# A change to a kernel

A Trainium2 kernel in Tile for eight cores. Each change is traced through the code before it is run; then its result is given, and at the end why.

## The inputs

From the reference program:

~~~python
D_MODEL = 1024
BATCH = 1
SEQ = 512
DEPTH = 1
D_MIX = D_MODEL
HEAD_DIM = 64
D_RWKV = D_MIX // 2
D_NSA = D_MIX - D_RWKV
RWKV_HEADS = D_RWKV // HEAD_DIM
NSA_Q_HEADS = D_NSA // HEAD_DIM
NSA_KV_HEADS = 2
NSA_GROUP = NSA_Q_HEADS // NSA_KV_HEADS
D_KV = NSA_KV_HEADS * HEAD_DIM
LORA_W = 64
LORA_A = 64
LORA_G = 128
RWKV_SIZES = (D_RWKV, D_RWKV, D_RWKV, LORA_W, LORA_A, LORA_G)
N_RWKV_COLS = sum(RWKV_SIZES)
CMP_BLOCK = 32
CMP_STRIDE = 16
CMP_HIDDEN = 256
SEL_BLOCK = 64
SEL_TOPK = 16
WINDOW = 512
Q_BLOCK = 128
NSA_SIZES = (D_NSA, D_KV, D_KV, D_KV, D_KV, D_KV, D_KV, 3 * NSA_Q_HEADS)
N_NSA_COLS = sum(NSA_SIZES)
N_IN = N_RWKV_COLS + N_NSA_COLS
D_FF = -(-8 * D_MODEL // (3 * 256)) * 256
NORM_EPS = 1e-6
GN_EPS = 64e-5
NEG = -1e30
BIG = 1e30
kernel_name = 'hybrid_rwkv7_nsa_block'
~~~

The reference program's inputs, by name, type and shape, before any split over the cores:

~~~text
x: bfloat16 [1, 512, 1024]
norm1_g: bfloat16 [1, 1024]
w_in: bfloat16 [1, 1024, 3096]
mu_shift: bfloat16 [1, 1792]
rwkv_w0: bfloat16 [1, 512]
rwkv_w2: bfloat16 [1, 64, 512]
rwkv_a0: bfloat16 [1, 512]
rwkv_a2: bfloat16 [1, 64, 512]
rwkv_g2: bfloat16 [1, 128, 512]
rwkv_k_k: bfloat16 [1, 512]
rwkv_k_a: bfloat16 [1, 512]
rwkv_r_k: bfloat16 [1, 8, 64]
rwkv_lnx_w: bfloat16 [1, 512]
rwkv_lnx_b: bfloat16 [1, 512]
nsa_pe_k: bfloat16 [1, 32, 64]
nsa_pe_v: bfloat16 [1, 32, 64]
nsa_cmp_k_w1: bfloat16 [1, 2048, 256]
nsa_cmp_k_w2: bfloat16 [1, 256, 64]
nsa_cmp_v_w1: bfloat16 [1, 2048, 256]
nsa_cmp_v_w2: bfloat16 [1, 256, 64]
w_out: bfloat16 [1, 1024, 1024]
norm2_g: bfloat16 [1, 1024]
ffn_w_gate: bfloat16 [1, 1024, 2816]
ffn_w_up: bfloat16 [1, 1024, 2816]
ffn_w_down: bfloat16 [1, 2816, 1024]
norm_f_g: bfloat16 [1024]
~~~

## The kernel

This version passes the check below. Parts that the changes do not touch are left out, as marked.

~~~python
import ml_dtypes
import numpy as np
import concourse.bass as bass
import concourse.tile as tile
from concourse import mybir
BF = mybir.dt.bfloat16
F32 = mybir.dt.float32
I32 = mybir.dt.int32
A = mybir.ActivationFunctionType
O = mybir.AluOpType
AX = mybir.AxisListType
GROUPS = [list(range(8))]
ALL = ("core_a", "core_b", "hbm")
NEG = -1e30
LW = -float(np.exp(-0.5))
def input_shard_spec():
    return {
        "rwkv_w0": (None, ALL),
        "rwkv_w2": (None, None, ALL),
        "rwkv_a0": (None, ALL),
        "rwkv_a2": (None, None, ALL),
        "rwkv_g2": (None, None, ALL),
        "rwkv_k_k": (None, ALL),
        "rwkv_k_a": (None, ALL),
        "rwkv_r_k": (None, ALL, None),
        "rwkv_lnx_w": (None, ALL),
        "rwkv_lnx_b": (None, ALL),
        "nsa_cmp_k_w1": (None, None, ("core_b", "hbm")),
        "nsa_cmp_v_w1": (None, None, ("core_b", "hbm")),
        "ffn_w_gate": (None, None, "hbm"),
        "ffn_w_up": (None, None, "hbm"),
        "ffn_w_down": (None, "hbm", None),
    }
K_ID, K_ID2, K_LA, K_L8, K_U8, K_O8, K_O16, K_O32, K_IND = 0, 128, 192, 320, 384, 448, 512, 576, 640
K_CM = 642
K_N = 707
def const_table():
# ... lines 38 to 51 left out
    t[:, K_CM + 64] = 1.0 / 64
    return t.astype(ml_dtypes.bfloat16)
def core_table():
    t = np.zeros((8, 128, 2), np.float32)
    for c in range(8):
        t[c, :, 0] = 2.0 ** -(c + 1.0)
        t[c, 64 * (c % 2) : 64 * (c % 2) + 64, 1] = 1.0
    return t
def kernel(tc, ins, outs):
    with (
        tc.sbuf_pool(name="w", bufs=1) as W,
        tc.sbuf_pool(name="cst", bufs=1) as C,
        tc.sbuf_pool(name="act", bufs=1) as P,
        tc.sbuf_pool(name="tmp", bufs=2) as R,
        tc.psum_pool(name="psr", bufs=5) as PA,
        tc.psum_pool(name="psn", bufs=2) as PB,
        tc.psum_pool(name="pso", bufs=1) as PO,
    ):
        k = Kern()
        k.tc, k.nc, k.ins, k.outs = tc, tc.nc, ins, outs
        k.W, k.C, k.P, k.R, k.PA, k.PB, k.PO = W, C, P, R, PA, PB, PO
        k.hall = P.tile([128, 8, 31], BF, name="hall")
        k.gall = P.tile([128, 8, 396], BF, name="gall")
        flat = k.gall[:].rearrange("p r c -> p (r c)")
        k.evn = flat[:, 0:1024].rearrange("p (r c) -> p r c", r=8)
        k.rx = [flat[:, 1024 + 512 * n : 1536 + 512 * n].rearrange("p (r c) -> p r c", r=8) for n in range(2)]
        k.evr = P.tile([128, 8, 128], BF, name="evr")[:]
        k.gsg = P.tile([128, 8, 64], BF, name="gsg")
        k.fat = P.tile([128, 8, 528], BF, name="fat")
        k.fa = [k.fat[:, :, 256 * n : 256 * n + 256] for n in range(2)]
        k.fs = k.fat[:, :, 512:520]
        k.xt = P.tile([128, 4, 1024], BF, name="xt")
        shared = [k.hall[:], k.gall[:], k.evr[:], k.gsg[:], k.fat[:]]
        with tc.collective(replica_groups=GROUPS, shared_outs=shared, sems=10) as cc:
            k.cc = cc
            k.run()
class Kern:
    def psa(self, name, shape=(128, 512), dt=F32):
        return self.PA.tile(list(shape), dt, tag="a", name=name)
    def psb(self, name, shape=(128, 512), dt=F32):
        return self.PB.tile(list(shape), dt, tag="b", name=name)
    def xv(self, c0, n):
        return self.xt[:].rearrange("p a b -> p (a b)")[:, c0 : c0 + n]
    def pso(self, name, shape=(128, 512), dt=F32):
        return self.PO.tile(list(shape), dt, tag="o", name=name)
    def run(self):
        nc = self.nc
        self.V, self.S, self.G, self.T = nc.vector, nc.scalar, nc.gpsimd, nc.tensor
        self.ldq = []
        self.loads()
        E = mybir.EngineType
        with self.tc.manual_schedule(engines={E.PE, E.DVE, E.Activation, E.Pool}):
            self.stage_a()
            self.inc_n = None
            rw, ns = self.rwkv(), self.nsa()
            done = False
            for n in rw:
                for _ in range(n or 0):
                    if not done:
                        done = next(ns, "end") == "end"
            for _ in ns:
                pass
            self.tail()
    def a2a(self, i, dst, src):
        return self.cc.remote_dma_broadcast_einops(dst, src, remote_sem=self.cc.sems[i], rearrange="R p S f -> S p R f")
    def gather(self, i, dst, src):
        return self.cc.remote_dma_broadcast_einops(dst, src, remote_sem=self.cc.sems[i], repeat="R p c -> S p R c")
    def wait(self, i, inc, dst):
        self.cc.wait_inc(self.cc.sems[i], inc, acquire=[dst])
    def loads(self):
        nc, ins, W, C, P = self.nc, self.ins, self.W, self.C, self.P
        V, S, G, T = self.V, self.S, self.G, self.T
        sy = nc.sync
        x, w_in, mu = ins["x"], ins["w_in"], ins["mu_shift"]
        wv = w_in[0].rearrange("(k p) c -> p k c", p=128)
        self.ones = C.tile([128, 512], BF, name="ones")
        V.memset(self.ones[:], 1.0)
        tl = C.tile([128, 1], F32, name="tl")
# ... lines 130 to 135 left out
        self.ct = C.tile([128, K_N], BF, name="ct")
        S.dma_start(out=self.ct[:], in_=ct[:, :])
        g1r = self.g1r = C.tile([8, 128], BF, name="g1r")
        S.dma_start(out=g1r[:], in_=ins["norm1_g"][0, :].rearrange("(k p) -> k p", p=128))
        rows = self.rows = C.tile([32, 128], BF, name="rows")
        V.memset(rows[:], 0.0)
        r3 = rows[:].rearrange("r (a b) -> r a b", a=2)
        lora2 = self.lora2 = W.tile([128, 2, 64], BF, name="lora2")
        pid_s = nc.sync.partition_id()
        self.pid_v = nc.vector.partition_id()
        self.wr = W.tile([128, 8, 3, 64], BF, name="wr")
        self.wl = W.tile([128, 8, 256], BF, name="wl")
        mrkv = mu[0, 0:1536].rearrange("(i h c) -> i h c", i=3, h=8)[:, bass.ds(pid_s, 1), :]
        sy.dma_start(out=r3[0:3], in_=mrkv.to_broadcast([3, 2, 64]))
        for i, nm in ((7, "rwkv_w0"), (8, "rwkv_a0"), (9, "rwkv_k_k"), (10, "rwkv_k_a")):
            sy.dma_start(out=r3[i : i + 1], in_=ins[nm][0:1, :].unsqueeze(1).to_broadcast([1, 2, 64]))
        self.ld(self.wl[:, :, 0:128], wv[:, :, 1536:1664])
        for i in (1, 0):
            self.ld(self.wr[:, :, i, :], wv[:, :, bass.ds(pid_s * 64 + 512 * i, 64)])
        self.pid_a = nc.scalar.partition_id()
        pid_g = self.pid_g = nc.gpsimd.partition_id()
        G.dma_start(out=r3[3:5], in_=mu[0, 1536:1664].rearrange("(i o c) -> i o c", i=2, o=1).to_broadcast([2, 2, 64]))
        for h in range(2):
            hs = slice(64 * h, 64 * h + 64)
            G.dma_start(out=lora2[hs, 0, :], in_=ins["rwkv_w2"][0])
        G.dma_start(out=r3[11:12], in_=ins["rwkv_r_k"][0, 0:1, :].unsqueeze(1).to_broadcast([1, 2, 64]))
        G.dma_start(out=rows[5:6, :], in_=mu[0:1, 1664:1792])
        G.dma_start(out=rows[16:24, :], in_=ins["norm2_g"][0, :].rearrange("(k p) -> k p", p=128))
        for h in range(2):
            hs = slice(64 * h, 64 * h + 64)
            G.dma_start(out=lora2[hs, 1, :], in_=ins["rwkv_a2"][0])
        self.core = C.tile([128, 2], F32, name="core")
        G.dma_start(out=self.core[:], in_=kt[bass.ds(pid_g, 1), :, :].rearrange("a p o -> (a p) o"))
        self.g2w = W.tile([128, 64], BF, name="g2w")
        G.dma_start(out=self.g2w[:], in_=ins["rwkv_g2"][0])
        self.per = C.tile([32, 128], BF, name="per")
        G.dma_start(out=self.per[:, 0:64], in_=ins["nsa_pe_k"][0])
        G.dma_start(out=self.per[:, 64:128], in_=ins["nsa_pe_v"][0])
        self.lnx = C.tile([128, 2, 64], BF, name="lnx")
        G.dma_start(out=self.lnx[:, 0], in_=ins["rwkv_lnx_w"][0, :].partition_broadcast(128))
        G.dma_start(out=self.lnx[:, 1], in_=ins["rwkv_lnx_b"][0, :].partition_broadcast(128))
        wn = self.wn = W.tile([128, 8, 516], BF, name="wn")
        gk = pid_s // 4
        for slot, src in enumerate((0, 1, 2, 4, 3, 5)):
            self.ld(wn[:, :, 64 + 64 * slot : 128 + 64 * slot], wv[:, :, bass.ds(gk * 64 + (2304 + 128 * src), 64)])
        self.ld(wn[:, :, 448:460], wv[:, :, bass.ds(gk * 12 + 3072, 12)])
        self.ld(self.wr[:, :, 2, :], wv[:, :, bass.ds(pid_s * 64 + 1024, 64)])
        self.ld(wn[:, :, 0:64], wv[:, :, bass.ds(pid_s * 64 + 1792, 64)])
        self.ld(self.wl[:, :, 128:256], wv[:, :, 1664:1792])
        w1 = self.w1 = W.tile([128, 32, 64], BF, name="w1")
        self.ld(w1[0:64], ins["nsa_cmp_k_w1"][0].rearrange("(l d) h -> d l h", d=64))
        self.ld(w1[64:128], ins["nsa_cmp_v_w1"][0].rearrange("(l d) h -> d l h", d=64))
        w2c = self.w2c = W.tile([128, 4, 64], BF, name="w2c")
        self.ld(w2c[0:64], ins["nsa_cmp_k_w2"][0].rearrange("(c p) d -> p c d", p=64))
        self.ld(w2c[64:128], ins["nsa_cmp_v_w2"][0].rearrange("(c p) d -> p c d", p=64))
        xres = self.xres = P.tile([128, 1024], BF, name="xres")
        xg = x[0].rearrange("(h c t) d -> h c t d", h=2, c=4)
        for h in range(2):
            self.ld(
                xres[64 * h : 64 * h + 64, :],
                xg[h, bass.ds(pid_s // 2, 1)].rearrange("a t d -> (a t) d"),
            )
        self.gf = C.tile([128, 2, 64], BF, name="gf")
        gfv = ins["norm_f_g"][:].rearrange("(n r f) -> n r f", n=2, r=8)
        for n in range(2):
            self.ld(self.gf[:, n, :], gfv[n, bass.ds(pid_s, 1), :].rearrange("a f -> (a f)").partition_broadcast(128))
        self.wo = W.tile([128, 8, 1024], BF, name="wo")
        wov = ins["w_out"][0].rearrange("(k p) c -> p k c", p=128)
        for k in (4, 5, 6, 7, 0, 1, 2, 3):
            self.ld(self.wo[:, k], wov[:, k])
        self.wg = W.tile([128, 8, 1408], BF, name="wg")
        self.wu = W.tile([128, 8, 1408], BF, name="wu")
        for k in range(8):
            for t, nm in ((self.wg, "ffn_w_gate"), (self.wu, "ffn_w_up")):
                self.ld(t[:, k], ins[nm][0, 128 * k : 128 * k + 128, :])
        self.rst = C.tile([128, 4, 64], F32, name="rst")
        V.memset(self.rst[:], 1.0)
        V.memset(self.rst[:, :, 0:1], 0.0)
        self.Pd = P.tile([128, 4, 66], F32, name="Pd")
        V.memset(self.Pd[:, :, 0:2], 1.0)
        self.ident = self.ct[:, K_ID : K_ID + 128]
        self.ident2 = self.ct[:, K_ID2 : K_ID2 + 64]
        self.ib = C.tile([128, 512], F32, name="ib")
        G.iota(self.ib[:], pattern=[[-1, 512]], base=384, channel_multiplier=1, allow_small_or_imprecise_dtypes=True)
        self.ic = C.tile([128, 4, 31], F32, name="ic")
        G.iota(self.ic[:], pattern=[[128, 4], [-16, 31]], base=-31, channel_multiplier=1, allow_small_or_imprecise_dtypes=True)
        self.anyok = C.tile([128, 4], F32, name="anyok")
# ... lines 223 to 229 left out
    WARM = 14
    DEPTH = 3
    def ld(self, out, in_, after=None):
        b = self.nc.sync.dma_start(out=out, in_=in_)
        q = self.ldq
        first = after or (q[-self.DEPTH] if len(q) >= self.DEPTH else None)
        if first is not None:
            self.tc.add_manual_dep(
                b.ins, first.name, mybir.DependencyInfo(mybir.DependencyClass.Sync, mybir.DependencyReason.DATA), reason="load pace"
            )
        q.append(b.ins)
    def load_down(self, after):
        W, sy = self.W, self.nc.sync
        wdv = self.ins["ffn_w_down"][0].rearrange("(k p) c -> p k c", p=128)
        parts = [(5, None), (4, "wn"), (2, "w1")]
        self.wd = []
        k0 = 0
        for i, (n, tag) in enumerate(parts):
            t = W.tile([128, n, 1024], BF, name=f"wd{i}", tag=tag or f"wd{i}")
            for q in range(n):
                self.ld(t[:, q], wdv[:, k0 + q, :], after if i == 0 and q < self.DEPTH else None)
                self.wd.append(t[:, q])
            k0 += n
    def act(self, out, in_, func, **kw):
        return self.S.activation(out, in_, func, **kw)
    def rsqrt_steps(self, dst, src, shape, name):
        V, R = self.V, self.R
        hx = R.tile(shape, F32, name=f"hx_{name}")
        t = R.tile(shape, F32, name=f"nt_{name}")
        y0 = R.tile(shape, I32, name=f"y0_{name}")
        y1 = R.tile(shape, F32, name=f"y1_{name}")
        V.tensor_scalar(y0[:], src.bitcast(I32), -0.5, 1597463007.0, O.mult, O.add)
        V.tensor_scalar(hx[:], src, -0.5, None, O.mult)
        y = y0[:].bitcast(F32)
        yield 0
        for d in (y1[:], dst):
            V.tensor_tensor(t[:], y, y, O.mult)
            yield 1
# ... lines 268 to 272 left out
    def rsqrt(self, *args):
        for _ in self.rsqrt_steps(*args):
            pass
    def rsqrt_cols(self, pairs):
        V, R = self.V, self.R
        n = len(pairs)
        def cols(nm, dt=F32):
            return [R.tile([128, 1], dt, name=f"{nm}_{i}") for i in range(n)]
        x, hx, y0, t, y1, y2 = cols("cx"), cols("chx"), cols("cy0", I32), cols("ct"), cols("cy1"), cols("cy2")
        for i, (a, b) in enumerate(pairs):
            if b is None:
                V.tensor_scalar(x[i][:], a, 1024e-6, None, O.add)
            else:
                V.tensor_scalar(x[i][:], a, b, 1024e-6, O.add, O.add)
        for i in range(n):
# ... lines 288 to 291 left out
        for d in (y1, y2):
# ... lines 293 to 296 left out
            y = [d[i][:] for i in range(n)]
        return y
    def stage_a(self):
        P, R, C = self.P, self.R, self.C
        V, S, G, T = self.V, self.S, self.G, self.T
        act = self.act
        uT = self.uT = self.fat
        V.memset(uT[:, :, 0:8], 0.0)
        wp = self.psb("warm")
        def warm(n):
            for _ in range(n):
                T.matmul(wp[:], self.ones[:, 0:128], self.ones[:], start=True, stop=True)
# ... lines 309 to 312 left out
        g1c = C.tile([128, 8], F32, name="g1c")
        xt = self.xt
        ssq = P.tile([128, 4], F32, name="ssq")
        ssx = P.tile([128, 1], F32, name="ssx")
        def sq_a(i, n, acc):
            j = R.tile([128, 1024], BF, name="junk", tag="sb0")
            act(j[:, 0:n], xt[:, i, 0:n], A.Square, accum_out=acc)
        def sq_v(i, n, acc):
            j = R.tile([128, 1024], BF, name="junk", tag="sb1")
            V.tensor_tensor_reduce(j[:, n:], xt[:, i, n:], xt[:, i, n:], 1.0, 0.0, O.mult, O.add, acc)
# ... lines 323 to 330 left out
        rstd = P.tile([128, 4], F32, name="rstd1")
        self.rsqrt(rstd[:], ssq[:], [128, 4], "n1")
        dgs = []
        for i in range(4):
            dg = P.tile([128, 128], BF, name=f"diag{i}")
            V.tensor_scalar(dg[:], self.ident, rstd[:, i : i + 1], None, O.mult)
            dgs.append(dg)
        for pr in range(2):
            for q in range(4):
                tp = self.psa("tp", (128, 2, 2, 128))
                for a in range(2):
                    for k in range(2):
                        kk = 2 * q + k
                        T.matmul(tp[:, k, a, :], xt[:, 2 * pr + a, 128 * kk : 128 * kk + 128], dgs[2 * pr + a][:], start=True, stop=True)
                cols = slice(8 + 256 * pr, 264 + 256 * pr)
                if q % 2 == 0:
                    V.tensor_tensor(
                        uT[:, 2 * q : 2 * q + 2, cols],
                        tp[:].rearrange("p k a t -> p k (a t)"),
                        g1c[:, 2 * q : 2 * q + 2].unsqueeze(2).to_broadcast([128, 2, 256]),
                        O.mult,
                    )
                else:
                    for k in range(2):
                        act(uT[:, 2 * q + k, cols], tp[:, k].rearrange("p a t -> p (a t)"), A.Copy, scale=g1c[:, 2 * q + k : 2 * q + k + 1])
        us = self.us = P.tile([128, 8, 128], BF, name="us")
        V.tensor_copy(us[:], uT[:, :, bass.ds((self.pid_v % 4) * 128 + 8, 128)])
        ug = self.ug = P.tile([128, 8, 65], BF, name="ug")
        V.tensor_copy(ug[:], uT[:, :, bass.ds(self.pid_v * 64 + 7, 65)])
        cp = self.psb("cp")
        T.matmul(cp[:, 0:32], self.rows[:], self.ident[0:32, 0:32], start=True, stop=True)
        cs = self.cs = C.tile([128, 32], F32, name="cs")
        V.tensor_copy(cs[:], cp[:, 0:32])
        om = self.om = C.tile([128, 12], F32, name="om")
        V.tensor_scalar(om[:], cs[:, 0:12], -1.0, 1.0, O.mult, O.add)
        hw = self.hw = C.tile([128, 4], F32, name="hw")
        V.tensor_scalar(hw[:], cs[:, 7:11], 0.5, None, O.mult)
        c0 = self.c0 = C.tile([128, 1], F32, name="c0")
        V.tensor_scalar(c0[:], cs[:, 10:11], -0.5, 1.0, O.mult, O.add)
        self.rkb = C.tile([128, 1], BF, name="rkb")
        V.tensor_copy(self.rkb[:], cp[:, 11:12])
    def proj(self, name, lw):
        t = self.psa(name)
        for k in range(8):
            for half in range(2):
                self.T.matmul(
                    t[64 * half : 64 * half + 64, 0:257],
                    lw(k),
                    self.uT[:, k, 7 + 256 * half : 264 + 256 * half],
                    start=(k == 0),
                    stop=(k == 7),
                )
        return t
    def shift(self, pt, i, dt, name):
        tt = self.R.tile([128, 256], F32, name="sh")
        self.act(tt[:], pt[:, 0:256], A.Copy, scale=self.cs[:, i : i + 1])
        o = self.P.tile([128, 256], dt, name=name)
        self.V.scalar_tensor_tensor(o[:], pt[:, 1:257], self.om[:, i : i + 1], tt[:], O.mult, O.add)
        return o
    def shift_full(self, pt, i, dt, name, eng=None):
        tt = self.R.tile([128, 513], F32, name="shf", tag="sb1")
        (eng or self.V).memset(tt[:, 0:1], 0.0)
        self.act(tt[:, 1:513], pt[:], A.Copy, scale=self.cs[:, i : i + 1])
        o = self.P.tile([128, 512], dt, name=name)
        self.V.scalar_tensor_tensor(o[:], pt[:], self.om[:, i : i + 1], tt[:, 0:512], O.mult, O.add)
        return o
    def heat(self, tile, n, cols=512):
        for _ in range(n):
            self.T.matmul(tile[:, 0:cols], self.ones[:, 0:128], self.ones[:, 0:cols], start=True, stop=True)
    def hc(self, fn):
        for c in range(4):
            for h in range(2):
                fn(slice(64 * h, 64 * h + 64), h, c)
    def rwkv(self):
        P, R, C = self.P, self.R, self.C
        V, S, G, T = self.V, self.S, self.G, self.T
        act, cs, hw = self.act, self.cs, self.hw
        wr, wl, ct = self.wr, self.wl, self.ct
        def v4(t):
            return t[:].rearrange("p (c t) -> p c t", c=4)
        def t256(name, dt=F32):
            return P.tile([128, 256], dt, name=name)
        kp = self.proj("kp", lambda k: wr[:, k, 1, :])
        k_ = self.shift(kp, 1, F32, "k_")
        dwp = self.proj("dwp", lambda k: wl[:, k, 0:64])
        sq = t256("sq", BF)
        act(sq[:], k_[:], A.Square, scale=cs[:, 9:10])
        dw_ = self.shift(dwp, 3, F32, "dw_")
        dap = self.proj("dap", lambda k: wl[:, k, 64:128])
        sp = self.psa("sp", (128, 2, 2))
        for j in range(2):
            T.matmul(sp[:, j, :], sq[:, 128 * j : 128 * j + 128], ct[:, K_IND : K_IND + 2], start=True, stop=True)
        tw = t256("tw", BF)
        act(tw[:], dw_[:], A.Tanh)
        s4 = R.tile([128, 4], F32, name="s4")
        V.tensor_scalar(s4[:], sp[:].rearrange("p j h -> p (j h)"), 1e-24, None, O.max)
        rn = R.tile([128, 4], F32, name="rn")
        self.rsqrt(rn[:], s4[:], [128, 4], "kk")
        rnx = P.tile([128, 2, 2, 64], BF, name="rnx")
        V.tensor_copy(rnx[:], rn[:].rearrange("p (j h) -> p j h", j=2).unsqueeze(3).to_broadcast([128, 2, 2, 64]))
        da_ = self.shift(dap, 4, BF, "da_")
        yield 3
        zw = self.psa("zw")
        for h in range(2):
            hs = slice(64 * h, 64 * h + 64)
            T.matmul(zw[hs, 0:256], self.lora2[hs, 0, :], tw[hs, :], start=True, stop=True)
        thw = t256("thw")
        act(thw[:], zw[:, 0:256], A.Tanh, scale=0.5, bias=hw[:, 0:1])
        rp = self.proj("rp", lambda k: wr[:, k, 0, :])
        za = self.psa("za")
        for h in range(2):
            hs = slice(64 * h, 64 * h + 64)
            T.matmul(za[hs, 0:256], self.lora2[hs, 1, :], da_[hs, :], start=True, stop=True)
        rnb = self.psa("rnb", (128, 2, 128))
# ... lines 445 to 449 left out
        cum = t256("cum")
        V.tensor_tensor_scan(cum[:], self.rst[:].rearrange("p c t -> p (c t)"), thw[:], 0.0, O.mult, O.add)
        kk = t256("kk")
        V.scalar_tensor_tensor(kk[:], k_[:], cs[:, 9:10], rnb[:].rearrange("p j t -> p (j t)"), O.mult, O.mult)
        Pi = t256("Pi")
# ... lines 455 to 463 left out
        AR = P.tile([128, 4, 2, 64], BF, name="AR")
# ... lines 465 to 482 left out
        PC = Pd[:, :, 65:66]
        N8 = P.tile([128, 4, 64], BF, name="N8")
        G1 = P.tile([128, 4, 3, 64], BF, name="G1")
        G2 = P.tile([128, 4, 2, 64], BF, name="G2")
        def mk(c0, n=64):
            return ct[:, c0 : c0 + n].unsqueeze(1).to_broadcast([128, 4, n])
        n8t = P.tile([128, 4, 64], BF, name="n8t")
        V.tensor_tensor(N8[:], p3[:], mk(K_L8), O.mult)
        V.tensor_tensor(n8t[:], p1[:, :, 0:64], mk(K_U8), O.mult)
        p1_ = P.tile([128, 4, 64], BF, name="p1_")
        p1t = P.tile([128, 4, 64], BF, name="p1t")
# ... lines 494 to 496 left out
        def qmm(name, g, l, r, add=None, n=64):
            t = self.psa(name, (128, 2, n))
            for h in range(2):
                hs = slice(64 * h, 64 * h + 64)
                if add is not None:
                    T.matmul(t[hs], self.ident2[hs, :], add[hs, 2 * g : 2 * g + 2], start=True, stop=False)
                for c in range(2):
                    T.matmul(t[hs, c], l[hs, 2 * g + c], r[hs, 2 * g + c], start=(add is None), stop=(add is None or c == 1))
            return t
        def evv(dst, g, t):
            V.tensor_copy(dst[:, 2 * g : 2 * g + 2], t[:])
        def evs(dst, g, t):
            act(dst[:, 2 * g : 2 * g + 2], t[:], A.Copy)
        def t4(name):
            return P.tile([128, 4, 64], BF, name=name)
# ... lines 512 to 551 left out
        dPC = P.tile([128, 4, 64], F32, name="dPC")
        G.tensor_tensor(dPC[:], mk(K_ID2), PC.to_broadcast([128, 4, 64]), O.mult)
        yield 2
        nat = P.tile([128, 3, 4, 64], BF, name="nat")
        for lv in range(3):
# ... lines 557 to 560 left out
            if lv == 0:
# ... lines 562 to 566 left out
                vm = P.tile([128, 4], F32, name="vm")
# ... lines 568 to 588 left out
            if lv == 1:
                lvp = self.psa("lvp", (128, 4, 64))
                self.hc(lambda hs, h, c: T.matmul(lvp[hs, c, :], G2[hs, c, 0, :], nat[hs, 0, c, :], start=True, stop=True))
                LV = t4("LV")
                act(LV[:], lvp[:], A.Copy)
            yield 2
        FZ = P.tile([128, 4, 2, 64], BF, name="FZ")
# ... lines 596 to 619 left out
        def pre(g, stop):
            h, c = g // 4, g % 4
            hs = slice(64 * h, 64 * h + 64)
            h2 = slice(64 * ((g + 1) // 4), 64 * ((g + 1) // 4) + 64)
            sc = self.psa("sc", (128, 64))
            T.matmul(sc[h2, :], FZ[hs, c, 1], LV[hs, c], start=True, stop=False)
            T.matmul(sc[h2, :], nat[hs, 2, c], nat[hs, 0, c], start=False, stop=stop)
            return sc
        def yout(g):
            h, c = g // 4, g % 4
            hs = slice(64 * h, 64 * h + 64)
            o = yps[hs, c]
            T.matmul(o, FZ[hs, c, 0], LV[hs, c], start=True, stop=False)
            T.matmul(o, G2[hs, c, 1], nat[hs, 0, c], start=False, stop=(g == 0))
            if g > 0:
                T.matmul(o, qT[hs, c], St[hs, c], start=False, stop=True)
        gw, gb = self.gate(vm, rk, nat)
        sc = pre(0, True)
        bst = P.tile([128, 4, 6], F32, name="bst")
        mv = P.tile([128, 4, 2], F32, name="mv")
        yn = P.tile([128, 4, 64], F32, name="yn", tag="thw")
        yo = P.tile([128, 4, 64], BF, name="yo")
# ... lines 642 to 660 left out
        ve = R.tile([128, 4], F32, name="ve")
        V.tensor_scalar(ve[:], mv[:, :, 1], 64e-5, None, O.add)
        rs = R.tile([128, 4], F32, name="rs")
# ... lines 664 to 685 left out
    def gate_pre(self):
        P, V, R = self.P, self.V, self.R
# ... lines 688 to 691 left out
        tt = P.tile([128, 65], F32, name="dgt")
        self.act(tt[:], dg[:], A.Copy, scale=self.cs[:, 5:6])
        d_ = P.tile([128, 64], F32, name="dg_")
# ... lines 695 to 697 left out
        sg = P.tile([128, 64], BF, name="sg")
        self.G.tensor_scalar(sg[:], d_[:], 0.5, 0.5, O.mult, O.add)
        self.inc_g = self.gather(7, self.gsg[:], sg[:])
    def gate(self, vm, rk, nat):
        P, V, G, T = self.P, self.V, self.G, self.T
        self.wait(7, self.inc_g, self.gsg[:])
        sg = self.gsg[:].rearrange("p r t -> p (r t)")
        gp = self.psa("gp", (128, 4, 64))
# ... lines 706 to 711 left out
        bon = P.tile([128, 4], F32, name="bon")
        V.tensor_copy(bon[:], bp[:])
        gs = P.tile([128, 4, 64], F32, name="gs", tag="kP")
        self.act(gs[:], gp[:], A.Copy)
        gw = P.tile([128, 4, 64], F32, name="gw", tag="asig")
        gb = P.tile([128, 4, 64], F32, name="gb", tag="dw_")
        def bc(t):
            return t.unsqueeze(1).to_broadcast([128, 4, 64])
# ... lines 720 to 725 left out
    def nsa(self):
        P, R, C = self.P, self.R, self.C
        V, S, G, T = self.V, self.S, self.G, self.T
# ... lines 729 to 736 left out
        pay = P.tile([128, 396], BF, name="pay")
# ... lines 738 to 742 left out
        g12 = P.tile([128, 12], F32, name="g12")
# ... lines 744 to 748 left out
        kc = P.tile([128, 16, 34], BF, name="kc")
# ... lines 750 to 753 left out
        for k in range(8):
            for d in range(2):
                T.matmul(qp[64 * d : 64 * d + 64], wn[:, k, 0:64], uT[:, k, 8:520], start=(k == 0), stop=(k == 7))
            if k == 5:
                self.wait(8, inc_k, self.gall[:])
                act(
                    kc[:, :, 1:33].rearrange("p l (r j) -> p r j l", r=4),
# ... lines 761 to 764 left out
                ksw, vn = P.tile([128, 512], BF, name="ksw"), P.tile([128, 4, 128], BF, name="vn")
                G.tensor_copy(ksw[:].rearrange("p (j t) -> p j t", j=4), mine4[:, :, 128:256])
                G.tensor_copy(vn[:], mine4[:, :, 256:384])
                gt = P.tile([128, 4, 3], F32, name="gt")
# ... lines 769 to 771 left out
        qT2 = P.tile([128, 512], BF, name="qT2")
# ... lines 773 to 775 left out
        for l in range(32):
            for i in range(2):
                hs = slice(64 * i, 64 * i + 64)
                c0 = 2 * (l // 16)
                T.matmul(hid[hs, l // 16, :], w1[hs, l, :], kc[hs, l % 16, c0 : c0 + 32], start=(l % 16 == 0), stop=(l % 16 == 15))
            if l % 8 == 8 - 1:
                yield
        V.tensor_copy(gt[:], self.gall[:, bass.ds(half * 4, 4), bass.ds((pid_v % 4) * 3 + 384, 3)])
        hx = P.tile([128, 31], F32, name="hx")
        cb = P.tile([128, 2], F32, name="cb")
# ... lines 786 to 789 left out
        u = P.tile([128, 31], F32, name="gu")
# ... lines 791 to 793 left out
        hb = P.tile([128, 31], BF, name="hb")
        den = P.tile([128, 4, 3], F32, name="den")
        rd = P.tile([128, 4, 3], F32, name="rd")
# ... lines 797 to 801 left out
        def st_score(u):
            qi, a = u
            n = 128 * (qi + 1)
            r = slice(64 * a, 64 * a + 64)
            sp = self.psb("sps")
            pass
            T.matmul(sp[:, 0:n], qT2[r, 128 * qi : 128 * qi + 128], ksw[r, 0:n], start=True, stop=True)
            ex[u] = sp
        def st_max(u):
            qi, a = u
            n = 128 * (qi + 1)
            sp = ex[u]
            sb = R.tile([128, 512], F32, name=f"sb{a}")
            mx = R.tile([128, 1], F32, name=f"mx{a}")
            V.tensor_tensor_reduce(sb[:, 0:n], sp[:, 0:n], self.ib[:, 384 - 128 * qi : 512], 1.0, 3e38, O.add, O.min, mx[:])
            ex[u] = sb, mx
        def st_exp(u):
            qi, a = u
            n = 128 * (qi + 1)
            sb, mx = ex[u]
            pb = R.tile([128, 512], BF, name=f"pb{a}")
            act(pb[:, 0:n], sb[:, 0:n], A.Exp, scale=-1.0, bias=mx[:, 0:1], accum_out=den[:, qi, 1 + a : 2 + a])
            ex[u] = pb
        def st_dg(u):
            qi, a = u
            i = 1 + a
            V.reciprocal(rd[:, qi, i : i + 1], den[:, qi, i : i + 1])
            dg = P.tile([128, 128], BF, name="dgu", tag=f"diag{units.index(u) % 4}")
            G.tensor_scalar(dg[:], self.ident, rd[:, qi, i : i + 1], gt[:, qi, i : i + 1], O.mult, O.mult)
            ex[u] = ex[u], dg
        def st_tr(u):
            qi, a = u
            pb, dg = ex[u]
            pt = self.psa("ptp", (128, 4, 128), F32)
            for kj in range(qi + 1):
                T.matmul(pt[:, kj, :], pb[:, 128 * kj : 128 * kj + 128], dg[:], start=True, stop=True)
            ex[u] = pt
        def st_ev(u):
            qi, a = u
            pt = ex[u]
            ptb = R.tile([128, 4, 128], BF, name=f"ptb{a}")
            if a == 0:
                V.tensor_copy(ptb[:, 0 : qi + 1], pt[:, 0 : qi + 1])
            else:
                act(ptb[:, 0 : qi + 1], pt[:, 0 : qi + 1], A.Copy)
            ex[u] = ptb
        def st_av(u):
            qi, a = u
            for kj in range(qi + 1):
                for d in range(2):
                    last = u == units[-1] and kj == qi
                    T.matmul(oT[64 * d : 64 * d + 64, 128 * qi : 128 * qi + 128], vn[:, kj, 64 * a : 64 * a + 64], ex[u][:, kj, :], start=False, stop=last)
        def cmp_steps():
            act(u[:], u[:], A.Tanh, scale=float(np.sqrt(2.0 / np.pi)))
            G.tensor_scalar(u[:], u[:], 0.5, 0.5, O.mult, O.add)
            G.tensor_tensor(hb[:], u[:], hx[:], O.mult)
            inc_h = self.gather(0, self.hall[:], hb[:])
            yield
            yield
            yield
            self.wait(0, inc_h, self.hall[:])
            hg = P.tile([128, 4, 31], BF, name="hg")
            V.tensor_copy(hg[:], self.hall[:, bass.ds((pid_v // 4) * 4, 4), :])
            yield
            kv = self.psa("kcmp", (128, 2, 64))
# ... lines 867 to 870 left out
            kcT = P.tile([64, 32], BF, name="kcT")
            vc = P.tile([32, 64], BF, name="vc")
# ... lines 873 to 880 left out
            scs = P.tile([128, 4, 31], F32, name="scs")
            V.tensor_tensor(scs[:], sc[:, :, 0:31], self.ic[:], O.add)
            cmx = P.tile([128, 4], F32, name="cmx")
            V.tensor_reduce(cmx[:], scs[:], AX.X, O.min)
            V.tensor_tensor(scs[:], scs[:], cmx[:].unsqueeze(2).to_broadcast([128, 4, 31]), O.subtract)
            yield
            pc = P.tile([128, 4, 31], BF, name="pc")
            act(pc[:], scs[:], A.Exp, scale=-1.0)
            yield
            V.tensor_reduce(den[:, :, 0], pc[:], AX.X, O.add)
            V.reciprocal(rd[:, :, 0], den[:, :, 0])
            V.tensor_tensor(rd[:, :, 0], rd[:, :, 0], gt[:, :, 0], O.mult)
            V.tensor_tensor(rd[:, :, 0], rd[:, :, 0], self.anyok[:], O.mult)
            yield
            V.tensor_tensor(pc[:], pc[:], rd[:, :, 0:1].to_broadcast([128, 4, 31]), O.mult)
            yield
            tp = self.psa("pcp", (128, 4, 128), BF)
# ... lines 898 to 900 left out
            pct = P.tile([32, 4, 128], BF, name="pct")
# ... lines 902 to 905 left out
            yield
        mine = self.xv(1024, 1024).rearrange("p (r t) -> p r t", r=8)
        m5 = mine.rearrange("p (g two) (h t) -> p two h g t", two=2, h=2)
        def fin():
            for h in (1, 0):
                src = oT[:, 256 * h : 256 * h + 256].rearrange("p (g t) -> p g t", g=4).unsqueeze(1).to_broadcast([128, 2, 4, 64])
                act(m5[:, :, h], src, A.Copy, scale=self.core[:, 1:2])
        def at(f, i):
            if 0 <= i < 8:
                f(units[i])
# ... lines 916 to 930 left out
        for _ in cmp_:
            yield
        fin()
        self.inc_n = self.a2a(1, self.evn, mine)
        yield
    def arrived(self, i, inc, src, eng):
        self.wait(i, inc, src)
        e = self.P.tile([128, 4, 128], BF, name=f"e{i}", tag=("cum", "Pi")[i - 1])
        e4 = src.rearrange("p (i two) t -> p i two t", two=2)
        add = eng.tensor_tensor(e[:], e4[:, :, 0], e4[:, :, 1], O.add)
        if i == 2:
            self.load_down(add.ins)
        return e
    def out_proj(self, e, c0):
        T = self.T
        if c0 == 4:
            self.hp = [(self.psa(f"hp{i}"), c, w) for i, (c, w) in enumerate(((0, 512), (512, 256), (768, 256)))]
            gp0 = self.gp0 = self.psa("gp_", (128, 4, 128))
# ... lines 949 to 953 left out
        for t, c, w in self.hp:
            for k in range(4):
                T.matmul(t[:, 0:w], e[:, k, :], self.wo[:, c0 + k, c : c + w], start=False, stop=(c0 == 0 and k == 3))
    def tail(self):
        P, R, C = self.P, self.R, self.C
        V, S, G, T = self.V, self.S, self.G, self.T
        act, wo = self.act, self.wo
        self.out_proj(self.arrived(1, self.inc_n, self.evn, V), 4)
        self.out_proj(self.arrived(2, self.inc_r, self.evr, V), 0)
        hp = self.hp
        ss = P.tile([128, 2], F32, name="ss2")
        hb = P.tile([128, 1024], BF, name="hbf", tag="AR")
        j = R.tile([128, 1024], BF, name="junk", tag="sb0")
        u2T = P.tile([128, 8, 128], BF, name="u2T", tag="G1")
        cs = self.cs
        V.tensor_copy(hb[:, 0:512], hp[0][0][:])
        act(hb[:, 512:768], hp[1][0][:, 0:256], A.Copy)
        V.tensor_copy(hb[:, 768:1024], hp[2][0][:, 0:256])
        gp0 = self.gp0
        for hh in range(2):
            tp = self.psb("tp2", (128, 4, 128), BF)
            for k in range(4):
                kk = 4 * hh + k
                T.transpose(tp[:, k, :], hb[:, 128 * kk : 128 * kk + 128], self.ident)
            if hh:
                for k in range(4):
                    act(u2T[:, 4 + k, :], tp[:, k, :], A.Copy, scale=cs[:, 20 + k : 21 + k])
                continue
            V.tensor_tensor(
                u2T[:, 4 * hh : 4 * hh + 4, :], tp[:], cs[:, 16 + 4 * hh : 20 + 4 * hh].unsqueeze(2).to_broadcast([128, 4, 128]), O.mult
            )
        act(j[:, 0:512], hb[:, 0:512], A.Square, accum_out=ss[:, 0:1])
        act(j[:, 512:1024], hb[:, 512:1024], A.Square, accum_out=ss[:, 1:2])
        (r2,) = self.rsqrt_cols([(ss[:, 0:1], ss[:, 1:2])])
        rstd2 = P.tile([128, 1], F32, name="rstd2")
        V.tensor_scalar(rstd2[:], r2, 32.0, None, O.mult)
        dg = R.tile([128, 128], BF, name="diag0")
        V.tensor_scalar(dg[:], self.ident, rstd2[:, 0:1], None, O.mult)
        rb_ps = self.psb("rbp", (128, 128))
        rbc = P.tile([128, 128], F32, name="rbc")
        h_ = self.xv(0, 2048).bitcast(F32)
        for t, c, w in hp:
            act(h_[:, c : c + w], t[:, 0:w], A.Copy, scale=0.5)
        aT = P.tile([128, 11, 128], BF, name="aT")
        for f0 in range(0, 11, 4):
            nf = min(4, 11 - f0)
            gp_ = gp0 if f0 == 0 else self.psb("gp_", (128, 4, 128))
            up_ = self.psa("up_", (128, 4, 128))
            for dst, wt in ((gp_, self.wg), (up_, self.wu)):
                order = [(f, k) for f in range(nf) for k in range(8)]
                opened = f0 == 0 and wt is self.wg
                if opened:
                    order = [(f, k) for kh in range(2) for f in range(nf) for k in range(4 * kh, 4 * kh + 4)]
                for f, k in order:
                    st_ = k == 0 and not opened
                    T.matmul(dst[:, f, :], wt[:, k, 128 * (f0 + f) : 128 * (f0 + f) + 128], u2T[:, k, :], start=st_, stop=(k == 7 and (f == nf - 1 or not opened)))
                if f0 == 0 and wt is self.wu:
                    T.matmul(rb_ps[:], self.ones[:, 0:128], dg[:], start=True, stop=True)
                    V.tensor_copy(rbc[:], rb_ps[:])
            th = R.tile([128, 4, 128], F32, name="th", tag="sb0")
            sl_ = R.tile([128, 4, 128], F32, name="sl_", tag="sb1")
            V.tensor_tensor(sl_[:, 0:nf], gp_[:, 0:nf], rbc[:].unsqueeze(1).to_broadcast([128, nf, 128]), O.mult)
            act(th[:, 0:nf], sl_[:, 0:nf], A.Tanh, scale=0.5)
            V.scalar_tensor_tensor(sl_[:, 0:nf], th[:, 0:nf], 1.0, sl_[:, 0:nf], O.add, O.mult)
            V.scalar_tensor_tensor(aT[:, f0 : f0 + nf], sl_[:, 0:nf], 0.5, up_[:, 0:nf], O.mult, O.mult)
        fins = []
        txs = []
        for n in range(2):
            ns = slice(512 * n, 512 * n + 512)
            dp = self.psa("dp")
            for f in range(11):
                T.matmul(dp[:], aT[:, f, :], self.wd[f][:, ns], start=(f == 0), stop=(f == 10))
            tx = P.tile([128, 8, 64], BF, name=f"tx{n}")
            V.scalar_tensor_tensor(tx[:].rearrange("p s f -> p (s f)"), dp[:], rstd2[:, 0:1], h_[:, ns], O.mult, O.add)
            fins.append(self.a2a(3 + n, self.rx[n], tx[:]))
        gi = []
        ssf = [P.tile([128, 4], F32, name=f"ssf{n}") for n in range(2)]
        for n in range(2):
            self.wait(3 + n, fins[n], self.rx[n])
            rx4 = self.rx[n].rearrange("p (g two) f -> p g two f", two=2)
            ys = P.tile([128, 4, 64], F32, name=f"ys{n}", tag=("k_", "kk")[n])
            V.tensor_tensor(ys[:], rx4[:, :, 0, :], rx4[:, :, 1, :], O.add)
            fin = P.tile([128, 256], BF, name=f"fin{n}")
            sq = P.tile([128, 4, 64], F32, name=f"sqf{n}", tag=("cum", "Pi")[n])
            G.tensor_tensor(
                fin[:].rearrange("p (g f) -> p g f", g=4), ys[:], self.gf[:, n].unsqueeze(1).to_broadcast([128, 4, 64]), O.mult
            )
            for g in range(4):
                V.tensor_tensor_reduce(sq[:, g], ys[:, g], ys[:, g], 1.0, 0.0, O.mult, O.add, ssf[n][:, g : g + 1])
            if n == 1:
                hl = P.tile([128, 8], BF, name="hl")
                V.tensor_tensor(ssf[1][:], ssf[1][:], ssf[0][:], O.add)
                V.tensor_copy(hl[:, 0:4], ssf[1][:])
                V.tensor_tensor(hl[:, 4:8], ssf[1][:], hl[:, 0:4], O.subtract)
                inc_s = self.gather(9, self.fs, hl[:])
            gi.append(self.gather(5 + n, self.fa[n], fin[:]))
        self.wait(9, inc_s, self.fs)
        st2 = P.tile([128, 4], F32, name="st2")
        V.tensor_reduce(st2[:], self.fs.rearrange("p r (h g) -> p g r h", h=2), AX.XY, O.add)
        st = P.tile([128, 4], F32, name="st_f")
        V.tensor_scalar(st[:], st2[:], 1.0 / 1024, 1e-6, O.mult, O.add)
        rf = P.tile([128, 4], F32, name="rf")
        self.rsqrt(rf[:], st[:], [128, 4], "fin")
        for n in range(2):
            self.wait(5 + n, gi[n], self.fa[n])
        of = self.xv(0, 4096).rearrange("p (g n r f) -> p g n r f", g=4, n=2, r=8)
        og = self.outs[0][0].rearrange("(h g t) f -> g h t f", h=2, g=4)
        for g in (0, 2, 1, 3):
            for n in range(2):
                src = self.fa[n][:, :, 64 * g : 64 * g + 64]
                if g != 1:
                    V.tensor_scalar(of[:, g, n], src, rf[:, g : g + 1], None, O.mult)
                else:
                    act(of[:, g, n], src, A.Copy, scale=rf[:, g : g + 1])
            self.nc.sync.dma_start(out=og[g], in_=self.xv(1024 * g, 1024))
~~~

## The check

Each version is built for the chip and then run in the instruction-level simulator with its race detector on. The run must end, and the outputs must be finite and agree with the reference within bounds. A version can fail by a data race, a semaphore race, a deadlock, NaN or inf, wrong values, a read of memory that it has not written, or a refusal by the build. The simulator fills memory that was never written with NaN and refuses most reads of bytes that still belong to an earlier tile. Tile gives a tile its slot at its first write; tiles of one tag take their slots in the order in which the code first writes them, while other ready work may be reordered; a deadlock over slots is found when the kernel is built.

## Change 1, to the kernel above

~~~diff
--- before.py
+++ after.py
@@ -12,6 +12,7 @@
 GROUPS = [list(range(8))]
 ALL = ("core_a", "core_b", "hbm")
 NEG = -1e30
+CUT = 240
 LW = -float(np.exp(-0.5))
 def input_shard_spec():
     return {
@@ -74,12 +75,12 @@
         k.gall = P.tile([128, 8, 396], BF, name="gall")
         flat = k.gall[:].rearrange("p r c -> p (r c)")
         k.evn = flat[:, 0:1024].rearrange("p (r c) -> p r c", r=8)
-        k.rx = [flat[:, 1024 + 512 * n : 1536 + 512 * n].rearrange("p (r c) -> p r c", r=8) for n in range(2)]
+        k.rx = [flat[:, c : c + 8 * f].rearrange("p (r c) -> p r c", r=8) for c, f in ((1024, 80), (1664, 48))]
         k.evr = P.tile([128, 8, 128], BF, name="evr")[:]
         k.gsg = P.tile([128, 8, 64], BF, name="gsg")
         k.fat = P.tile([128, 8, 528], BF, name="fat")
-        k.fa = [k.fat[:, :, 256 * n : 256 * n + 256] for n in range(2)]
-        k.fs = k.fat[:, :, 512:520]
+        k.fa = [k.fat[:, :, 0:CUT], k.fat[:, :, CUT:512]]
+        k.fs = k.gsg[:].rearrange("p r t -> p (r t)")[:, 0:128].rearrange("p (r c) -> p r c", r=8)
         k.xt = P.tile([128, 4, 1024], BF, name="xt")
         shared = [k.hall[:], k.gall[:], k.evr[:], k.gsg[:], k.fat[:]]
         with tc.collective(replica_groups=GROUPS, shared_outs=shared, sems=10) as cc:
@@ -195,10 +196,11 @@
                 xres[64 * h : 64 * h + 64, :],
                 xg[h, bass.ds(pid_s // 2, 1)].rearrange("a t d -> (a t) d"),
             )
-        self.gf = C.tile([128, 2, 64], BF, name="gf")
-        gfv = ins["norm_f_g"][:].rearrange("(n r f) -> n r f", n=2, r=8)
-        for n in range(2):
-            self.ld(self.gf[:, n, :], gfv[n, bass.ds(pid_s, 1), :].rearrange("a f -> (a f)").partition_broadcast(128))
+        self.gf = C.tile([128, 128], BF, name="gf")
+        gfv = ins["norm_f_g"][:]
+        for c0, f, o in ((0, 80, 0), (640, 48, 80)):
+            src = gfv[c0 : c0 + 8 * f].rearrange("(r f) -> r f", r=8)[bass.ds(pid_s, 1), :]
+            self.ld(self.gf[:, o : o + f], src.rearrange("a f -> (a f)").partition_broadcast(128))
         self.wo = W.tile([128, 8, 1024], BF, name="wo")
         wov = ins["w_out"][0].rearrange("(k p) c -> p k c", p=128)
         for k in (4, 5, 6, 7, 0, 1, 2, 3):
@@ -1016,53 +1018,56 @@
             act(th[:, 0:nf], sl_[:, 0:nf], A.Tanh, scale=0.5)
             V.scalar_tensor_tensor(sl_[:, 0:nf], th[:, 0:nf], 1.0, sl_[:, 0:nf], O.add, O.mult)
             V.scalar_tensor_tensor(aT[:, f0 : f0 + nf], sl_[:, 0:nf], 0.5, up_[:, 0:nf], O.mult, O.mult)
-        fins = []
-        txs = []
-        for n in range(2):
-            ns = slice(512 * n, 512 * n + 512)
-            dp = self.psa("dp")
-            for f in range(11):
-                T.matmul(dp[:], aT[:, f, :], self.wd[f][:, ns], start=(f == 0), stop=(f == 10))
-            tx = P.tile([128, 8, 64], BF, name=f"tx{n}")
-            V.scalar_tensor_tensor(tx[:].rearrange("p s f -> p (s f)"), dp[:], rstd2[:, 0:1], h_[:, ns], O.mult, O.add)
-            fins.append(self.a2a(3 + n, self.rx[n], tx[:]))
-        gi = []
-        ssf = [P.tile([128, 4], F32, name=f"ssf{n}") for n in range(2)]
-        for n in range(2):
-            self.wait(3 + n, fins[n], self.rx[n])
+        parts = ((0, 80, ((0, 512), (512, 128))), (640, 48, ((640, 384),)))
+        rin, gi = [], []
+        sums = P.tile([128, 16], BF, name="sums")
+        ssf = sums[:].bitcast(F32)
+        fin = P.tile([128, 512], BF, name="fin")
+        def down(n):
+            c0, f, pieces = parts[n]
+            tx = P.tile([128, 8 * f], BF, name=f"tx{n}")
+            for p0, w in pieces:
+                dp = self.psa("dp")
+                for k in range(11):
+                    T.matmul(dp[:, 0:w], aT[:, k, :], self.wd[k][:, p0 : p0 + w], start=(k == 0), stop=(k == 10))
+                V.scalar_tensor_tensor(tx[:, p0 - c0 : p0 - c0 + w], dp[:, 0:w], rstd2[:, 0:1], h_[:, p0 : p0 + w], O.mult, O.add)
+            return self.a2a(3 + n, self.rx[n], tx[:].rearrange("p (s f) -> p s f", s=8))
+        def summed(n):
+            f = parts[n][1]
+            self.wait(3 + n, rin[n], self.rx[n])
             rx4 = self.rx[n].rearrange("p (g two) f -> p g two f", two=2)
-            ys = P.tile([128, 4, 64], F32, name=f"ys{n}", tag=("k_", "kk")[n])
+            ys = P.tile([128, 4, f], F32, name=f"ys{n}", tag=("AR", "k_")[n])
             V.tensor_tensor(ys[:], rx4[:, :, 0, :], rx4[:, :, 1, :], O.add)
-            fin = P.tile([128, 256], BF, name=f"fin{n}")
-            sq = P.tile([128, 4, 64], F32, name=f"sqf{n}", tag=("cum", "Pi")[n])
-            G.tensor_tensor(
-                fin[:].rearrange("p (g f) -> p g f", g=4), ys[:], self.gf[:, n].unsqueeze(1).to_broadcast([128, 4, 64]), O.mult
-            )
+            G.tensor_tensor(fin[:, 320 * n : 320 * n + 4 * f].rearrange("p (g f) -> p g f", g=4), ys[:], self.gf[:, 80 * n : 80 * n + f].unsqueeze(1).to_broadcast([128, 4, f]), O.mult)
+            sq = [P.tile([128, 4, f], F32, name=f"sq{e}{n}", tag=t) for e, t in zip("va", ("sqv", "G1"))]
             for g in range(4):
-                V.tensor_tensor_reduce(sq[:, g], ys[:, g], ys[:, g], 1.0, 0.0, O.mult, O.add, ssf[n][:, g : g + 1])
-            if n == 1:
-                hl = P.tile([128, 8], BF, name="hl")
-                V.tensor_tensor(ssf[1][:], ssf[1][:], ssf[0][:], O.add)
-                V.tensor_copy(hl[:, 0:4], ssf[1][:])
-                V.tensor_tensor(hl[:, 4:8], ssf[1][:], hl[:, 0:4], O.subtract)
-                inc_s = self.gather(9, self.fs, hl[:])
-            gi.append(self.gather(5 + n, self.fa[n], fin[:]))
+                if g % 2 == 0 or n == 0:
+                    act(sq[1][:, g], ys[:, g], A.Square, accum_out=ssf[:, 4 * n + g : 4 * n + g + 1])
+                else:
+                    V.tensor_tensor_reduce(sq[0][:, g], ys[:, g], ys[:, g], 1.0, 0.0, O.mult, O.add, ssf[:, 4 * n + g : 4 * n + g + 1])
+        rin.append(down(0))
+        summed(0)
+        rin.append(down(1))
+        gi.append(self.gather(5, self.fa[0], fin[:, 0:CUT]))
+        summed(1)
+        inc_s = self.gather(9, self.fs, sums[:])
+        gi.append(self.gather(6, self.fa[1], fin[:, CUT:512]))
         self.wait(9, inc_s, self.fs)
         st2 = P.tile([128, 4], F32, name="st2")
-        V.tensor_reduce(st2[:], self.fs.rearrange("p r (h g) -> p g r h", h=2), AX.XY, O.add)
+        V.tensor_reduce(st2[:], self.fs.bitcast(F32).rearrange("p r (n g) -> p g r n", n=2), AX.XY, O.add)
         st = P.tile([128, 4], F32, name="st_f")
         V.tensor_scalar(st[:], st2[:], 1.0 / 1024, 1e-6, O.mult, O.add)
         rf = P.tile([128, 4], F32, name="rf")
         self.rsqrt(rf[:], st[:], [128, 4], "fin")
         for n in range(2):
             self.wait(5 + n, gi[n], self.fa[n])
-        of = self.xv(0, 4096).rearrange("p (g n r f) -> p g n r f", g=4, n=2, r=8)
         og = self.outs[0][0].rearrange("(h g t) f -> g h t f", h=2, g=4)
         for g in (0, 2, 1, 3):
-            for n in range(2):
-                src = self.fa[n][:, :, 64 * g : 64 * g + 64]
+            for c0, f, n in ((0, 80, 0), (640, 48, 1)):
+                src = self.fat[:, :, 320 * n + f * g : 320 * n + f * g + f]
+                dst = self.xv(1024 * g + c0, 8 * f).rearrange("p (r f) -> p r f", r=8)
                 if g != 1:
-                    V.tensor_scalar(of[:, g, n], src, rf[:, g : g + 1], None, O.mult)
+                    V.tensor_scalar(dst, src, rf[:, g : g + 1], None, O.mult)
                 else:
-                    act(of[:, g, n], src, A.Copy, scale=rf[:, g : g + 1])
+                    act(dst, src, A.Copy, scale=rf[:, g : g + 1])
             self.nc.sync.dma_start(out=og[g], in_=self.xv(1024 * g, 1024))
~~~

### Trace

1. The diff, in order.
 - `CUT = 240` is a new global.
 - `rx` views of `gall` become (1024, 8x80) and (1664, 8x48).
 - `fa` splits `fat` columns at 240; `fs` moves from `fat` columns 512:520 to the first 128 elements of `gsg`.
 - `gf` becomes flat [128,128], loaded in an 80-column and a 48-column piece.
 - The tail's down projection, pair sum, squares and gathers become `down` and `summed`, with new tiles `sums`, `fin`, `sqv` and new uses of tags `AR`, `k_`, `G1`. Semaphores 3, 4, 5, 6, 9 stay.
 - The final loop reads `fat` with part-dependent offsets.

2. Receive buffers. `gall` has 8*396 = 3168 elements. `evn` is 0:1024, `rx[0]` is 1024:1664, `rx[1]` is 1664:2048. They are disjoint and cover exactly the old range. The a2a source `tx[:].rearrange("p (s f) -> p s f", s=8)` is [128,8,80], then [128,8,48], matching the views.

3. `down` by hand. For n=0 the first piece is p0=0, w=512: matmuls into one bank, `start=(k == 0)`, eleven steps; columns 0:512 of `tx0` are written. The second piece is p0=512, w=128, into 512:640. All 640 columns are written before the a2a. For n=1, p0=640, w=384, written to 0:384. Each output stays within one 2 KiB bank, and each piece has its own `psa` tile, so no `start` clears another open group. `psa` has five slots. The earlier `hp` tiles are read into `h_`, and `gp0` and the `up_` tiles are read by Vector, before the dp evictions, so slots return. The third dp is matched by `scalar_tensor_tensor`, which reads it.

4. Could the new order hang? Vector must run `ys` of part 0, behind `self.wait(3 + n, rin[n], self.rx[n])`, before evicting the dp of part 1. Every core issues a2a 3 in `down(0)`, whose operands do not depend on any core's part-1 work. So semaphore 3 can fill everywhere, then a2a 4 goes out, then semaphore 4 fills. PE does not need Vector to start dp of part 1, since a slot is free. `rin[0]` is appended before `summed(0)` reads it, and `rin[1]` before `summed(1)`. No cycle appears here.

5. Tags. `AR` holds `hbf` at 2048 bytes; `ys0` needs 4*80*4 = 1280. `k_` was [128,256] F32, 1024 bytes; `ys1` needs 768. `G1` holds `u2T` at 2048; the `sqa` tiles need 1280 and 768. Are the earlier tenants done? `hbf` is last read by the transposes and the two Square activations, all earlier in their engines' order. `u2T` is last read by the gate and up matmuls, before the down matmuls. `sqa1` follows the writes of `sqa0`, on the same engine. Each slot wait looks backward only, so it is satisfiable.

6. For n=0 the condition `g % 2 == 0 or n == 0` is always true, so tile `sqv0` is created and never written. A tile takes its slot at its first write, so `sqv0` holds none and `sqv1` gets the one slot. Nothing reads `sqv`, so its unwritten groups 0 and 2 are harmless. New space is about 1280 bytes for `sqv`; `fin` equals the two old halves and the `tx` sum is unchanged. The full SBUF total needs left-out tiles and is skipped.

7. The sums. `sums` is 16 bf16, 32 bytes; `ssf` is its F32 view with 8 columns. Writers: n=0 ACT columns 0 to 3; n=1 ACT columns 4 and 6, Vector 5 and 7. All eight are written before `gather(9, self.fs, sums[:])`. The accumulators are F32, so no low-precision accumulation arises. The receiver views `fs` [128,8,16] as F32 [128,8,8] and reduces `"p r (n g) -> p g r n"` over r and n, giving [128,4]: the sum of both parts over all cores for each g. This replaces the hi/lo pair correctly.

8. Do raw F32 halves travelling as bf16 produce a NaN? A low half can have a NaN bit pattern when read as bf16. The gather has bf16 on both sides, so no cast occurs and the bytes move unchanged. The only arithmetic read is `self.fs.bitcast(F32)`, which sees whole words. Whether a checker inspects DMA data by dtype cannot be told from the printed lines; nothing in the arithmetic turns non-finite.

9. `fs` now shares bytes with `gsg`, read by PE in `gate`. Could a remote core's gather 9 land while a slower core still reads `sg`? A sender issues gather 9 only after `summed(1)`, whose operands need semaphore 4 from all eight cores. Each core raises that through `tx1`, computed from a dp matmul issued after `gate`'s matmuls on the same PE. The Trainium skill's TensorE page says matmuls start and complete in program order, so the `gsg` reads are finished. `gate`'s inner lines are partly left out, but it runs inside `rwkv()`, before `tail`. Gather 7's writes were acquired by `wait(7, ...)` before that. Semaphores 7 and 9 remain separate, so no wait can count the other's increments.

10. `fat` as `fa[0]`. Gather 5 now leaves before part 1 arrives, but after semaphore 3 from all cores. The projections' `uT` reads precede `tx0` on every core, by the same chain through PE order. The old `fs` columns 512:520 are no longer written or read after `uT`.

11. `fin` and the split. Part 0 writes columns 80g of 0:320; gather 5 sends 0:240, i.e. groups 0 to 2, fully written. Part 1 writes 320 + 48g, up to 512. Gather 6 sends 240:512, covering group 3 of part 0 and all of part 1, after `summed(1)`. The part-1 write does not touch bytes that gather 5 may still be reading.

12. Final reads. For n=0, g=0: `fat` columns 0:80; g=2: 160:240; g=3: 240:320, which lies in `fa[1]`. For n=1: 320:368 up to 464:512. Both waits, 5 and 6, come before the loop. Destinations are `xv(1024*g, 640)` and `xv(1024*g + 640, 384)`: 1024 columns per g, all written before the store. The a2a gave core r columns c0 + r*f, matching the `"p (r f) -> p r f"` layout. The F32 `h_` occupying the first 2048 elements of `xt` is last read for `tx1`, before these writes.

13. `gf`. Part 0 loads `norm_f_g[0:640]` row pid of 80 into 0:80; part 1 loads 640:1024 row pid of 48 into 80:128. `self.gf[:, 80 * n : 80 * n + f]` reads 0:80, then 80:128. Still two `ld` calls, so the pacing list is unchanged. Operands of the GpSimd multiply are all SBUF, which that engine can reach.

14. Weighing: the riskiest new access is the remote write of `fs` into `gsg`; it is closed by `self.wait(3 + n, rin[n], self.rx[n])` with n=1, which needs every core's post-gate work. The residual doubt is the bf16 transport of F32 bits and the never-written `sqv0`; neither gives a shown failure. The forecast is that the version will pass.

Verdict before the run: it passes the check (chance of passing: 79 in 100).

### Result

The version produced NaN or inf.

~~~text
concourse.bass_interp.WorkerFailure: Worker process crashed during simulation: 1 (exit code 1), 3 (exit code 1), 4 (exit code 1), 5 (exit code 1), 6 (exit code 1), 8 (exit code 1)
Worker 1 raised bass_rust.NonfiniteError: sums_1721 has 2 nan elements, 0.09765625%
(The other workers' errors are in this exception's `raised`, and on stderr.)
~~~

## Trying a fix

Worker 1's message says that `sums_1721` has 2 NaN elements, 0.09765625%. Two of 128*16 = 2048 is that share, so the tile was judged as bf16; as F32 it has 1024 elements. `ssf = sums[:].bitcast(F32)` puts eight F32 sums there, and `gather(9, self.fs, sums[:])` reads the same bytes as bf16. Mantissa bits in a low half can spell a bf16 NaN, although the sum is finite. Step 8 raised this hazard but left it open. The line declaring `sums` as BF set it off. A repair can send finite bf16 numbers that retain the sums' accuracy: eight rounded values and eight remainders fill the same 16 columns. An F32 message would also need the shared bf16 `gsg` to accept another dtype. No other printed send carries reinterpreted bits.

~~~diff
--- before.py
+++ after.py
@@ -1021,6 +1021,7 @@
         parts = ((0, 80, ((0, 512), (512, 128))), (640, 48, ((640, 384),)))
         rin, gi = [], []
-        sums = P.tile([128, 16], BF, name="sums")
-        ssf = sums[:].bitcast(F32)
+        sums = P.tile([128, 8], F32, name="sums")
+        ssf = sums[:]
+        hl = P.tile([128, 16], BF, name="hl")
         fin = P.tile([128, 512], BF, name="fin")
         def down(n):
@@ -1051,9 +1052,11 @@
         gi.append(self.gather(5, self.fa[0], fin[:, 0:CUT]))
         summed(1)
-        inc_s = self.gather(9, self.fs, sums[:])
+        V.tensor_copy(hl[:, 0:8], ssf)
+        V.tensor_tensor(hl[:, 8:16], ssf, hl[:, 0:8], O.subtract)
+        inc_s = self.gather(9, self.fs, hl[:])
         gi.append(self.gather(6, self.fa[1], fin[:, CUT:512]))
         self.wait(9, inc_s, self.fs)
         st2 = P.tile([128, 4], F32, name="st2")
-        V.tensor_reduce(st2[:], self.fs.bitcast(F32).rearrange("p r (n g) -> p g r n", n=2), AX.XY, O.add)
+        V.tensor_reduce(st2[:], self.fs.rearrange("p r (h g) -> p g r h", h=4), AX.XY, O.add)
         st = P.tile([128, 4], F32, name="st_f")
         V.tensor_scalar(st[:], st2[:], 1.0 / 1024, 1e-6, O.mult, O.add)
~~~

Every sent element is now a real bf16 number: columns 0:8 round the eight sums, 8:16 hold the remainders. Reducing over r and h=4 adds both parts and both halves for each g, with the accuracy of the earlier pair. The added tile takes 32 bytes per partition, a small risk in a total that is partly unprinted. The message width is unchanged. The larger doubt is a race over `gsg` or `fat` that the NaN hid; the exchange chain argues against it. Chance of passing: 86 in 100.

The patched version passed the check.

The pass bears out the bf16 reading of the F32 sums as the fault; the two hunks were tested together, and the patched version was not run on a chip. It cures the reported fault and gives up exact transport and two Vector instructions saved. The try's "would also need the shared bf16 `gsg`" is too strong: `fs` could be its own F32 tile listed in `shared`.

## Why change 1 failed

Values are tested in the dtype of the view through which an instruction or a DMA reads them, which fits the message and the passing run. Before the change, `hl` carried bf16 values made by `tensor_copy` and `O.subtract`, so no raw half was sent.

On a chip a copy without a cast moves the bytes unchanged and `self.fs.bitcast(F32)` reads whole words, so only the checker objects (not run).

The trace in hindsight. Step 8 reached the exact place and did not settle it. It saw that a low half can have a NaN bit pattern, left open whether a checker inspects DMA data by dtype, and let the case go because "The only arithmetic read is `self.fs.bitcast(F32)`". That weighed arithmetic reads alone, while the check fails on a NaN or inf in what an instruction or a DMA reads, in the dtype of its view.

The printed lines gave the size of the risk: 128*8 words per core, each with a low half. For random bits about 1 in 256 of these is non-finite, so about four are to be expected on a core. Step 14 then ranked the `gsg` reuse as the riskiest access and left the bf16 transport as a residual doubt. The patched version passes with `fs` still in `gsg`, so that reuse was not a fault that the check finds.

Step 7 is right that the F32 sums cover every column; covering them did not make their halves valid bf16 values. Its last sentence, that this replaces the hi/lo pair correctly, is therefore false under the check: the old pair was finite in bf16 and the raw halves need not be.

To carry over. When a change keeps F32 values in a bf16 tile and sends that tile under its bf16 dtype, count how many low halves would read as NaN or infinity, since one is enough to fail; this simulator tests the values in the dtype of the view through which the send reads them, even where no instruction computes in that dtype.
